# A change to a kernel

A Trainium2 kernel in raw Bass. Each change is traced through the code before it is run; then its result is given, and at the end why.

## The inputs

From the reference program:

~~~python
D_MODEL = 1024
BATCH = 1
SEQ = 1024
DEPTH = 2
GRID_W = 64
CTX_LEN = 256
N_GROUPS = 4
GROUP_W = D_MODEL // N_GROUPS
MIX_W = N_GROUPS * GROUP_W
N_H = 4
HEAD_DIM = GROUP_W // N_H
ROT_DIM = HEAD_DIM // 2
ROPE_THETA = 10000.0
Q_BLOCK = 128
DIFF_QK = HEAD_DIM // 2
MLA_Q_RANK = D_MODEL // 4
MLA_KV_RANK = D_MODEL // 8
MLA_NOPE = HEAD_DIM
MLA_ROPE = ROT_DIM
GLA_DK = HEAD_DIM // 2
GLA_GATE_RANK = 16
GLA_GATE_NORM = 16.0
RET_DK = HEAD_DIM // 2
CHUNK = 64
FFN_HIDDEN = -(-8 * D_MODEL // (3 * 256)) * 256
RMS_EPS = 1e-6
IN_SIZES = (
    N_H * 2 * DIFF_QK, N_H * 2 * DIFF_QK, N_H * HEAD_DIM,
    MLA_Q_RANK, MLA_KV_RANK, MLA_ROPE,
    N_H * GLA_DK, N_H * GLA_DK, N_H * HEAD_DIM, N_H * HEAD_DIM,
    GLA_GATE_RANK, GLA_GATE_RANK,
    N_H * RET_DK, N_H * RET_DK, N_H * HEAD_DIM, N_H * HEAD_DIM,
)
IN_WIDTH = sum(IN_SIZES)
IN_SPLITS = tuple(int(s) for s in np.cumsum(IN_SIZES)[:-1])
kernel_name = 'hybrid_parallel_group_dit_trunk'
def setup_inputs(seed: int = 0) -> dict:
    key = jax.random.key(seed)
    ks = jax.random.split(key, 22)
    def nrm(k, shape, s):
        return jax.random.normal(k, shape, jnp.float32) * s
    eps = 2.0 ** (-5.0 - np.arange(N_H))
    ret_logit = jnp.asarray(np.log((1.0 - eps) / eps).astype(np.float32))
    return {
        'x': nrm(ks[0], (BATCH, SEQ, D_MODEL), 1.0),
        'c': nrm(ks[1], (BATCH, D_MODEL), 1.0),
        'ctx': nrm(ks[2], (BATCH, CTX_LEN, D_MODEL), 1.0),
        'c_ctx': nrm(ks[3], (D_MODEL,), 1.0),
        'ada_w': nrm(ks[4], (DEPTH, D_MODEL, 6 * D_MODEL), 0.5 * D_MODEL ** -0.5),
        'ada_b': nrm(ks[5], (DEPTH, 6 * D_MODEL), 0.02),
        'norm_g': 1.0 + nrm(ks[6], (DEPTH, 4, D_MODEL), 0.02),
        'w_in': nrm(ks[7], (DEPTH, D_MODEL, IN_WIDTH), D_MODEL ** -0.5),
        'diff_lam': nrm(ks[8], (DEPTH, 4, DIFF_QK), 0.1),
        'diff_norm': 1.0 + nrm(ks[9], (DEPTH, HEAD_DIM), 0.02),
        'mla_q_norm': 1.0 + nrm(ks[10], (DEPTH, MLA_Q_RANK), 0.02),
        'mla_kv_norm': 1.0 + nrm(ks[11], (DEPTH, MLA_KV_RANK), 0.02),
        'mla_w_uq': nrm(ks[12], (DEPTH, MLA_Q_RANK, N_H * (MLA_NOPE + MLA_ROPE)), MLA_Q_RANK ** -0.5),
        'mla_w_ukv': nrm(ks[13], (DEPTH, MLA_KV_RANK, N_H * (MLA_NOPE + HEAD_DIM)), MLA_KV_RANK ** -0.5),
        'gla_w_gate': nrm(ks[14], (DEPTH, 2, GLA_GATE_RANK, N_H * GLA_DK), GLA_GATE_RANK ** -0.5),
        'gla_b_gate': nrm(ks[15], (DEPTH, 2, N_H * GLA_DK), 0.1),
        'gla_norm': 1.0 + nrm(ks[16], (DEPTH, HEAD_DIM), 0.02),
        'ret_decay': ret_logit + nrm(ks[17], (DEPTH, 2, N_H), 0.01),
        'ret_norm': 1.0 + nrm(ks[18], (DEPTH, HEAD_DIM), 0.02),
        'w_out': nrm(ks[19], (DEPTH, MIX_W, D_MODEL), MIX_W ** -0.5),
        'ffn_w_in': nrm(ks[20], (DEPTH, D_MODEL, 2 * FFN_HIDDEN), D_MODEL ** -0.5),
        'ffn_w_out': nrm(ks[21], (DEPTH, FFN_HIDDEN, D_MODEL), FFN_HIDDEN ** -0.5),
    }
def setup_inputs(seed=0):
    import zlib
    import numpy as np
    out = dict(_drawn_inputs(seed))
    spreads = {}
    factors = {'diff_lam': 5.914,
     'diff_norm': 8.0,
     'mla_q_norm': 8.0,
     'mla_kv_norm': 8.0,
     'gla_b_gate': 5.286,
     'gla_norm': 8.0,
     'ret_norm': 8.0}
    for name, (base, spread) in spreads.items():
        noise = np.random.default_rng([zlib.crc32(name.encode()), seed]).standard_normal(out[name].shape)
        drawn = base * np.exp(spread * noise) if base else spread * noise
        out[name] = jnp.asarray(drawn.astype(out[name].dtype))
    for name, factor in factors.items():
        out[name] = (out[name] * factor).astype(out[name].dtype)
    return out
~~~

## The kernel

This version passes the check below. Parts that the changes do not touch are left out, as marked.

~~~python
from contextlib import ExitStack
import concourse.bass as bass
from concourse import mybir
F32 = mybir.dt.float32
F32R = mybir.dt.float32r
ALU = mybir.AluOpType
ACT = mybir.ActivationFunctionType
AX = mybir.AxisListType
P = 128
BANK = 512
D = 1024
KD = D // P
CTX, LAT = 256, 1024
N = CTX + LAT
NT = N // P
CT = CTX // P
DEPTH = 2
NH = 4
HD = 64
DK = 32
# ... lines 21 to 44 left out
OUTS = 2 * NH
R_H = 0
R_A = KD * N
R_QKD = R_A
R_GR = R_QKD + 4 * N
R_QM = R_GR + 4 * N
R_KM = R_QM + 4 * N
R_VM = R_KM + 4 * N
R_VD = R_VM + NT * 256
R_GZ = R_VD + NT * 256
# ... lines 55 to 66 left out
def build(nc, t):
    ctx = ExitStack()
    with ctx:
        def sb(name, shape):
            return ctx.enter_context(nc.sbuf_tensor(name, shape, F32))
        made = {}
        def sem(name):
            if name not in made:
                made[name] = ctx.enter_context(nc.semaphore(name))
            return made[name]
        proj = nc.dram_tensor("proj", [N, IN_W], F32).ap()
        att = nc.dram_tensor("att", [N, 512], F32).ap()
        scans = nc.dram_tensor("scans", [N, 512], F32).ap()
# ... lines 80 to 83 left out
        def region(start, *dims, parts=P, dtype=F32):
            size = 1
            for d in dims:
                size *= d
            assert start + size <= ARENA
            key = (start, size, dtype is F32R)
            if key not in placed:
                name = f"{'part' if dtype is F32R else 'region'}_{start}_{size}"
                placed[key] = nc.alloc_sbuf_tensor_at(name, [P, size], dtype, offset=arena_at + 4 * start)
            a = placed[key][0:parts, :]
            if len(dims) == 2:
                a = a.rearrange("p (a b) -> p a b", a=dims[0])
            if len(dims) == 3:
                a = a.rearrange("p (a b c) -> p a b c", a=dims[0], b=dims[1])
            if len(dims) == 4:
                a = a.rearrange("p (a b c d) -> p a b c d", a=dims[0], b=dims[1], c=dims[2])
            return a
        def region_r(start, *dims):
            return region(start, *dims, dtype=F32R)
        psum = ctx.enter_context(nc.psum_tensor("psum", [P, 8 * BANK], F32))
        def bank(b, n=BANK, parts=P):
            return psum[0:parts, b * BANK:b * BANK + n]
        ident = sb("ident", [P, P])
# ... lines 107 to 110 left out
        heads = sb("heads", [P, NH])
# ... lines 112 to 164 left out
        for _n in NORMS:
# ... lines 166 to 170 left out
            _c += (_n["y"] is not None) + (_n["pre"] is not None)
# ... lines 172 to 175 left out
        def blocks(l):
            before = len(spans(0)) if l else 0
            return [(before + j, a, n) for j, (a, n) in enumerate(spans(first_token(l, True)))]
        def back(l, block=None):
            j = 0 if block is None else block[0] - (len(spans(0)) if l else 0) + 1
# ... lines 181 to 183 left out
            if block is None:
# ... lines 185 to 187 left out
        def unit_slots(w_at, block, size):
            second = w_at + 5 * size if block is None else H_HI + 2 * N if block[1] + block[2] == N else w_at
# ... lines 190 to 192 left out
        WF = [[W_AT + (3 * half + i) * KD * P for i in range(3)] for half in range(2)]
# ... lines 194 to 196 left out
        def take(*dims, parts=P):
            size = 1
            for d in dims:
                size *= d
            start = _at[0]
            _at[0] += -(-size // 8) * 8
            return region(start, *dims, parts=parts)
        T_IN = [region(R_H + s * IN_W, IN_W) for s in range(2)]
        T_RD, T_RM, T_RR = take(16, DK), [take(1, DK) for _ in range(2)], take(8, DK)
        T_S = [(take(n, DK), take(n, DK)) for n in (16, 1, 8, NH)]
        T_QN = [take(3, P) for _ in range(2)]
        T_QNT, T_GT = take(3, P), take(P, parts=2 * GR)
        T_G = [region(lam_at + 6 * DK + s * (2 * P + 2 * GR), 2 * P + 2 * GR) for s in range(2)]
        T_MQ, T_MK = take(NH, MQ), take(NH, MQ)
        def in_steps(eng, count, parts):
            lag = max(i for i, _ in parts)
            peeled = lag + lag % 2
            def step(t, s, known):
                for i, part in parts:
                    if known is None or 0 <= known - i < count:
                        part(t - i, (s - i) % 2)
            for t in range(peeled):
                step(t, t % 2, t)
            with eng.Fori(peeled // 2, count // 2) as u:
                for s in range(2):
                    step(2 * u + s, s, None)
            for t in range(count, count + lag):
                step(t, t % 2, t)
# ... lines 225 to 229 left out
        ORDER = list(range(CT - 1, -1, -1)) + list(range(NT - 1, CT - 1, -1))
        CHUNKS = list(range(CC - 1, -1, -1)) + list(range(NC - 1, CC - 1, -1))
        _at[0] = R_VD
        VR = [take(NH, HD) for _ in range(4)]
        QBD = [[take(NH, P)] for _ in range(2)]
        KDTR = [take(2, NH, DK) for _ in range(2)]
# ... lines 236 to 238 left out
        for _s in range(2):
            QBD[_s].append(take(NH, P))
        MB = [take(NH * P) for _ in range(2)]
        SBDG = [take(2, 2, NH, HD) for _ in range(2)]
        KDTG = [take(2, 2, P) for _ in range(2)]
        assert _at[0] <= R_B + 4 * N
        _at[0] = R_B + 4 * N
        SBDR = [take(2, NH, HD) for _ in range(2)]
        MF = [take(NH, P) for _ in range(2)]
        SO = [take(NH * HD) for _ in range(2)]
        RMASK, RTMP = take(NH, P), take(2, NH, P)
        QDR = [take(2, P) for _ in range(2)]
        ST_R = take(NT, 2, HD)
        edge = take(2 * P)
        assert _at[0] <= ARENA
        ST_G = region(R_GZ, NC, 2, HD)
        LOADS = 4 * NT
        _at[0] = R_H
        A_QM = take(NH, P, parts=MQ)
# ... lines 258 to 264 stand in the diff
        A_OUT = region(R_GZ + NH * N, NT, OUTS * HD)
        Q_AT = R_GZ + NH * N + NT * OUTS * HD
        Q_STACK = region_r(Q_AT, 2, NH, P)[0:STACK]
        Q_HI = Q_AT + 2 * NH * P
        assert Q_HI + 2 * N <= ARENA
        K_HI, K_LO = R_H, R_H + 2 * N
        assert _at[0] <= R_A
# ... lines 272 to 320 stand in the diff
            if l == 0:
                out.append(Att(0, CT, 0, CT, 0))
                steps = CT * OUTS
            out.append(Att(CT, NT - CT, NT if l else CT, NT, steps))
            return out
        _at[0] = R_A
        F_HM = [take(D) for _ in range(2)]
        F_G = [take(512) for _ in range(2)]
        F_SG = [take(512) for _ in range(2)]
        F_SQ, F_OUTG = take(D), take(D)
        F_SS, F_RS = take(16), [take(16) for _ in range(2)]
        ADA_ROWS0 = region(R_B, ADA_FIRST * P, parts=2)
        F_ADA = [take(ADA_T, KD, BANK) for _ in range(2)]
        F_ROWS = take(ADA_T * BANK, parts=2)
        def fin_loop(l):
            return (0, NT, 0) if l == 0 else (CT, NT - CT, NT // 2)
# ... lines 337 to 349 left out
        def _(sp):
            for dst, name in ((ident, "c_ident"), (rope, "c_rope"), (heads, "c_heads"), (steps, "c_steps"), (sil_in, "cond")):
# ... lines 352 to 378 left out
            def norm(i):
# ... lines 380 to 387 left out
                if n["y"] is not None:
                    last = n["pre"] is None
# ... lines 390 to 414 left out
            def scan(l):
                tiles = proj.rearrange("(t p) c -> p t c", p=P)
                outs = scans.rearrange("(t p) c -> p t c", p=P)
# ... lines 418 to 427 left out
                def store(m):
                    part, n = m // NT, m % NT
                    if part % 2:
# ... lines 431 to 433 left out
                        sp.dma_start(outs[:, ORDER[n], at:at + 256], SO[r % 2]).then_inc(sem(f"so_out{r % 2}"), 16)
# ... lines 435 to 438 left out
                for m in range(LOADS - 4, LOADS):
                    store(m)
                for r in range(2):
                    sp.wait_ge(sem(f"so_out{r}"), 16 * NT * (l + 1))
                handover("sp", sp)
            def stack(l):
                sp.dma_start(region(R_VD, NT, 256), proj.rearrange("(t p) c -> p t c", p=P)[:, :, COL["dv"]:COL["dv"] + 256]
                             ).then_inc(sem("vd_in"), 16)
                sp.wait_ge(sem("vd_in"), 16 * (l + 1))
                handover("sp", sp)
# ... lines 449 to 455 stand in the diff
                handover("sp", sp)
            def finish(l):
                c0, count, base = fin_loop(l)
                sp.dma_start(F_OUTG, t["out_g"][l].partition_broadcast(P)).then_inc(sem("outg_in"), 16)
                with sp.Fori(0, count // 2) as u:
                    for s in range(2):
                        sp.wait_ge(sem("fin_turned"), 2 * base + 2 * u + s + 1)
                        tok = c0 + 2 * u + s
                        def rows(a):
# ... lines 465 to 470 left out
            def project_back(l, block=None):
                per, kk, _, _, w_at, units, _, _, _ = back(l, block)
                w = t["w_out"] if block is None else t["ffn_out"]
                raw = unit_slots(w_at, block, kk * P)[0]
                alone = int(raw[0] == raw[1])
                with sp.Fori(0, KD // 2) as u:
                    for s in range(2):
                        for j in range(per):
                            slot = j if per == 2 else s
                            sp.wait_ge(sem("wb_ready"), units + per * (2 * u + s) + j + 1 + alone)
                            sp.dma_start(region(raw[slot], kk * P), w[l, 2 * u + s, :, j * kk * P:(j + 1) * kk * P]
                                         ).then_inc(sem(f"wb_in{slot}"), 16)
                handover("sp", sp)
            def hidden(l, block):
                with sp.Fori(0, KH) as u:
                    for half in range(2):
                        sp.wait_ge(sem(f"wf_ready{half}"), block[0] * KH + u + 1)
                        sp.dma_start(region(WF[half][0], KD * P), t["ffn_in"][l, u, half]
                                     ).then_inc(sem(f"wf_in{half}"), 16)
# ... lines 490 to 506 left out
        def _(pe):
            mm = nc.tensor.matmul
            def mm3(out, a, b, start, stop):
                mm(out, a[0], b[0], start=start, stop=False)
                mm(out, a[0], b[1], start=False, stop=False)
                return mm(out, a[1], b[0], start=False, stop=stop)
# ... lines 513 to 515 left out
            def modulation_rows(b, w):
                for k in range(KD):
                    last = mm(bank(b, parts=2), sil[:, 2 * k:2 * k + 2], w[:, k, :], start=(k == 0), stop=(k == KD - 1))
                return last
            def modulation_turn(b, rows, n_m):
                for m in range(n_m):
                    last = nc.tensor.transpose(bank(b)[:, 2 * m:2 * m + 2], rows[:, m * P:(m + 1) * P], ident[0:2, 0:2])
                return last
            def first_modulation():
                pe.wait_ge(sem("sil_ready"), 1)
                for c in range(ADA_FIRST // ADA_M):
                    pe.wait_ge(sem(f"ada0_in{c}"), 16)
                    modulation_rows(c, region(R_H + c * ADA_M * D, KD, BANK)).then_inc(sem("ada0_made"), 1)
# ... lines 529 to 531 left out
            def norm(i):
                n = NORMS[i]
                c0 = n["c0"]
                if n["y"] is not None:
                    for c, w in spans(c0):
                        last = mm(psum[:, c - c0:c - c0 + w], ones[:], region(SQ_SUM, N)[:, c:c + w], start=True, stop=True)
                    last.then_inc(sem("sq_read"), 1)
                if n["pre"] is not None:
                    if n["y"] is not None:
# ... lines 541 to 605 left out
            def scan(l):
# ... lines 607 to 609 left out
                def turn_keys(g, n):
# ... lines 611 to 613 left out
                    elif g:
                        pe.wait_ge(sem("scm_kept"), base + NT - 1 + n)
                    out = bank(at % 2)
                    if g:
                        pe.wait_ge(sem("keys_ready"), l + 1)
                        for d in range(2):
                            last = nc.tensor.transpose(out[:, d * P:(d + 1) * P], E[d][:, KDE, n * P:(n + 1) * P], ident[:])
                    else:
                        last = nc.tensor.transpose(out[:, 0:P], region(R_GR, 4, N)[:, 3, n * P:(n + 1) * P], ident[:])
                    last.then_inc(sem("kt_turned"), 1)
                def increments(g, n):
# ... lines 625 to 631 left out
                    for d in range(2):
                        out = bank(2 + 4 * d + at % 2)
                        for c in range(2 if g else 1):
                            col = c * HD
                            for h in range(NH):
                                keys = KDTG[n % 2][:, c, d, h * DK:(h + 1) * DK] if g else KDTR[n % 2][:, d, h, :]
                                last = mm(out[h * DK:(h + 1) * DK, col:col + HD], keys, VR[m % 4][:, h, :], start=True,
                                          stop=True, skip_group_check=True)
                    last.then_inc(sem("u_made"), 1)
                def scores(g, r):
                    at, tile = NT * g + r, ORDER[r]
                    pe.wait_ge(sem("qbd_ready"), base + at + 1)
                    if g and r == 0:
                        pe.wait_ge(sem("u_fwd"), base + 2 * NT)
                        pe.wait_ge(sem("u_bwd"), base + 2 * NT)
                    if at >= 2:
                        pe.wait_ge(sem("scm_kept"), base + at - 1)
                    for d in range(2 if g else 1):
                        keys = E[d][:, KS] if g else region(R_GR, 4, N)[:, 3]
                        last = mm(bank(2 * d + r % 2), keys[:, tile * P:(tile + 1) * P],
                                  QBD[r % 2][d].rearrange("p h i -> p (h i)"), start=True, stop=True)
                    last.then_inc(sem("sc_made"), 1)
                def outputs(g, r):
                    at, tile = NT * g + r, ORDER[r]
                    m = 2 * NT * g + NT + r
                    out = bank(4 + r % 2, BANK if g else NH * HD)
# ... lines 658 to 662 left out
                    for d in range(2):
# ... lines 664 to 666 left out
                        mm(out, q, state, start=(d == 0), stop=False, skip_group_check=True)
                    pe.wait_ge(sem("scm_joined" if g else "scm_kept"), (NT * l if g else base) + r + 1)
                    wait_values(m)
                    for h in range(NH):
                        v = VR[m % 4][:, h, :]
                        if g:
                            part, v = out.rearrange("p (c h e) -> p c h e", c=2, h=NH)[:, :, h, :], v.unsqueeze(1).to_broadcast([P, 2, HD])
                        else:
                            part = out[:, h * HD:(h + 1) * HD]
                        last = mm(part, MF[r % 2][:, h, :], v, start=False, stop=(h == NH - 1), skip_group_check=True)
                    last.then_inc(sem("so_made"), 1)
                for g in range(2):
                    for n in range(NT + 1):
                        if n < NT:
                            turn_keys(g, n)
                        if n:
                            increments(g, n - 1)
                    for r in range(NT + 1):
                        if r < NT:
                            scores(g, r)
                        if r:
                            outputs(g, r - 1)
# ... lines 689 to 695 stand in the diff
                        if m in (1, 7):
# ... lines 697 to 702 stand in the diff
                            c, j = (2 * h + r - 1) // NH, (2 * h + r - 1) % NH
                            q, k = Q_STACK[:, c, j, :], K_STACK[c][:, j, :]
                        for c, w in (spans(0) if a.nk == NT else [(0, CTX)]):
                            at = 3 * (m % 2) * BANK + c
                            last = mm(psum[:, at:at + w], q, k[:, c:c + w], start=True, stop=True)
                        last.then_inc(sem("scored"), 1)
                    def turn(i, q, p):
                        n = a.step(i, q, p)
                        h = q // 2
                        if p == 0 and q % 2 == 0:
                            pe.wait_ge(sem("exp_done"), a.maps(i, 3 * h) + 1)
                        if p == 0 and q % 2 == 1:
                            pe.wait_ge(sem("maps_joined"), a.heads(i, h) + 1)
                        if begun(n):
                            pe.wait_ge(sem("pt_kept"), n)
                        src = (A_PD if q % 2 else A_PM)[h % 2]
                        first, end = a.pieces[p]
                        for kt in range(first, end):
# ... lines 721 to 744 stand in the diff
            def finish(l):
                c0, count, base = fin_loop(l)
                def modulate(t, s):
                    pe.wait_ge(sem(f"ada_in{s}"), 8 * ADA_T * (t - s) + 16 * ADA_T)
                    pe.wait_ge(sem("rows_kept"), t + 1)
                    for j in range(ADA_T):
                        last = modulation_rows(4 + j, F_ADA[s][:, j])
                    last.then_inc(sem("rows_made"), 1)
                def turn_tile(t, s):
                    T = 2 * base + t
# ... lines 755 to 760 left out
                    for k in range(KD):
                        last = nc.tensor.transpose(bank(2 * s + k // 4)[:, (k % 4) * P:(k % 4 + 1) * P],
                                                   F_HM[s][:, k * P:(k + 1) * P], ident[:])
# ... lines 764 to 766 left out
                in_steps(pe, count, [(1, turn_tile)] + ([(0, modulate)] if l == 0 else []))
                handover("pe", pe)
            def project_back(l, block=None):
                per, kk, src_at, _, w_at, units, chunks, t0, n = back(l, block)
                src = [region_r(at, KD if per == 1 else KH, N if per == 1 else FFN_T) for at in src_at]
                pieces = spans(t0) if per == 1 else [(0, n)]
                first = t0 if per == 1 else 0
                _, hi, lo = unit_slots(w_at, block, kk * P)
                with pe.Fori(0, KD // 2) as u:
                    for s in range(2):
                        for j in range(per):
                            slot = j if per == 2 else s
                            w = [region_r(at, kk, P) for at in (hi[slot], lo[slot])]
                            pe.wait_ge(sem("wb_ready"), units + per * (2 * u + s) + j + 3)
                            if j == 0:
                                pe.wait_ge(sem("yb_kept"), chunks + 2 * u + s + 1)
                            for a, m in pieces:
                                out = psum[:, 3 * s * BANK + a - first:3 * s * BANK + a - first + m]
                                for k in range(kk):
                                    last = mm3(out, [x[:, k, :] for x in w], [x[:, j * kk + k, a:a + m] for x in src],
                                               start=(j == 0 and k == 0), stop=(j == per - 1 and k == kk - 1))
                            last.then_inc(sem("yb_made"), 1)
                handover("pe", pe)
            def hidden(l, block):
                index, t0, n = block
                h = [region_r(at, KD, N) for at in (H_HI, H_LO)]
                with pe.Fori(0, KH) as u:
                    for half in range(2):
                        w = [region_r(at, KD, P) for at in WF[half][1:]]
                        pe.wait_ge(sem(f"wf_ready{half}"), index * KH + u + 2)
                        pe.wait_ge(sem("up_done" if half else "silu_done"), index * KH + u + 1)
                        for k in range(KD):
                            last = mm3(bank(half, n), [x[:, k, :] for x in w], [x[:, k, t0:t0 + n] for x in h],
                                       start=(k == 0), stop=(k == KD - 1))
                        last.then_inc(sem("up_made" if half else "gate_made"), 1)
# ... lines 802 to 818 left out
        def _(act):
# ... lines 820 to 824 left out
            def first_modulation():
                for c in range(ADA_FIRST // ADA_M):
                    act.wait_ge(sem("ada0_made"), c + 1)
                    nc.scalar.copy(ADA_ROWS0[:, c * BANK:(c + 1) * BANK], bank(c, parts=2)
# ... lines 829 to 940 left out
            def scan(l):
# ... lines 942 to 975 left out
                def keep_keys(n):
# ... lines 977 to 982 left out
                    for c in range(2):
                        rows = slice(c * CH, (c + 1) * CH)
                        last = nc.scalar.copy(KDTG[n % 2][rows, c].rearrange("p d k -> p (d k)"),
                                              bank(at % 2, 2 * P)[rows, :])
                    last.then_inc(sem("kdt_made1"), 1)
                def keep_increments(g, n):
                    at = NT * g + n
                    act.wait_ge(sem("u_made"), base + at + 1)
                    if g == 0:
                        if n != CT:
                            nc.scalar.copy(ST_R[:, n - 1 if n else NT - 1, 1, :], bank(6 + at % 2, HD))
                    else:
                        u = bank(6 + at % 2, 2 * HD).rearrange("p (c e) -> p c e", c=2)
                        if n in (0, CT):
                            nc.scalar.copy(ST_G[:, 2 * n, 1, :], u[:, 1, :])
                            if n == 0:
                                nc.scalar.copy(ST_G[:, NC - 1, 1, :], u[:, 0, :])
                        else:
                            nc.scalar.copy(ST_G[:, 2 * n - 1:2 * n + 1, 1, :], u)
                    act.drain().then_inc(sem("u_bwd"), 1)
                def spread_states(g, r):
# ... lines 1004 to 1007 left out
                    elif g == 0:
                        act.wait_ge(sem("zeros_r_set"), l + 1)
                    for h in range(NH):
                        rows = slice(h * DK, (h + 1) * DK)
                        if g:
                            last = nc.scalar.copy(SBDG[r % 2][rows, :, :, h, :],
                                                  ST_G[rows, 2 * tile:2 * tile + 2].rearrange("p c d e -> p d c e"))
                        else:
                            last = nc.scalar.copy(SBDR[r % 2][rows, :, h, :], ST_R[rows, tile])
                    last.then_inc(sem("sbd_ready"), 1)
                def keep_outputs(g, r):
# ... lines 1019 to 1022 left out
                    for c in range(2 if g else 1):
                        rows = slice(c * CH, (c + 1) * CH) if g else slice(0, P)
                        last = nc.scalar.copy(SO[at % 2][rows, :], bank(4 + r % 2)[rows, c * 256:(c + 1) * 256])
# ... lines 1026 to 1049 left out
            def stack(l):
                qk = region(R_QKD, 4, N)
                nc.scalar.copy(region_r(K_HI, 2, N), qk[:, 2:4, :]).then_inc(sem("qk_hi"), 1)
                nc.scalar.copy(region_r(Q_HI, 2, N), qk[:, 0:2, :]).then_inc(sem("qk_hi"), 1)
                act.drain()
                for c in range(2):
                    for j in range(NH):
                        nc.scalar.copy(K_STACK[c][0:DK, j, :], region_r(K_HI, 2, N)[j * DK:(j + 1) * DK, c, :].bitcast(F32))
                handover("act", act)
            def attend(l):
                for a in att_loops(l):
                    def soften(m, i):
                        h, r = m // 3, m % 3
                        act.wait_ge(sem("max_ready"), a.maps(i, m) + 1)
                        out = (A_PM[h % 2], A_PD[h % 2], A_PW)[r]
                        if r < 2 and (begun(i) or h >= 2):
                            act.wait_ge(sem("turned"), a.step(i, 2 * h - 3 + r, 0))
                        if r == 2 and begun(a.heads(i, h)):
                            act.wait_ge(sem("maps_joined"), a.heads(i, h))
                        at = 3 * (m % 2) * BANK
                        activation(out[:, 0:a.nk * P], psum[:, at:at + a.nk * P], ACT.Exp, bias=A_NM[:, m:m + 1],
# ... lines 1071 to 1082 stand in the diff
                        if i is not None:
                            soften(m, i)
                    att_tiles(a.count, act, slot)
                handover("act", act)
            def finish(l):
                c0, count, base = fin_loop(l)
                def square(t, s):
                    T = 2 * base + t
                    act.wait_ge(sem(f"fin_in{s}"), 64 * base + 32 * (t - s) + 64)
                    act.wait_ge(sem("fin_ss"), T + 1)
# ... lines 1093 to 1095 left out
                def rstd(t, s):
                    T = 2 * base + t
                    act.wait_ge(sem("fin_ss"), T + 2)
                    activation(F_RS[s], F_SS, ACT.Ln, scale=1.0 / HD, bias=eps[:, 0:1])
                    act.drain()
                    activation(F_RS[s], F_RS[s], ACT.Exp, scale=-0.5).then_inc(sem("fin_rs"), 1)
                def keep_rows(t, s):
                    act.wait_ge(sem("rows_made"), t + 3)
                    act.wait_ge(sem("rows_turned"), t + 1)
                    nc.scalar.copy(F_ROWS, psum[0:2, 4 * BANK:(4 + ADA_T) * BANK]).then_inc(sem("rows_kept"), 1)
                def keep(t, s):
                    act.wait_ge(sem("fin_turned"), 2 * base + t + 3)
                    for b in range(2):
                        last = nc.scalar.copy(region_r(MIX_HI, KD, NT, P)[:, 4 * b:4 * b + 4, c0 + t, :],
                                              bank(2 * s + b).rearrange("p (j c) -> p j c", j=4))
                    last.then_inc(sem("fin_kept_a"), 1)
                in_steps(act, count, ([(1, keep_rows)] if l == 0 else []) + [(0, square), (0, rstd), (1, keep)])
                handover("act", act)
            def project_back(l, block=None):
                per, kk, _, dst_at, w_at, units, chunks, t0, n = back(l, block)
                raw, hi, _ = unit_slots(w_at, block, kk * P)
                def chunk(c, s, is_first):
                    for j in range(per):
                        m = units + per * c + j
                        slot = j if per == 2 else s
                        act.wait_ge(sem(f"wb_in{slot}"), 8 * (m - slot) + 16)
                        act.wait_ge(sem("yb_made"), m + 1)
                        nc.scalar.copy(region_r(hi[slot], kk * P), region(raw[slot], kk * P)
# ... lines 1124 to 1126 left out
                def keep(c, s):
                    act.wait_ge(sem("sq_added"), chunks + c + 1)
                    act.wait_ge(sem("yb_made"), units + per * (c + 1) + 2)
                    activation(region(SQ_NEW, N)[:, t0:t0 + n], psum[:, 3 * s * BANK:3 * s * BANK + n], ACT.Square
                               ).then_inc(sem("sq_made"), 1)
                    nc.scalar.copy(region(dst_at, KD, N)[:, c, t0:t0 + n], psum[:, 3 * s * BANK:3 * s * BANK + n]
# ... lines 1133 to 1140 left out
            def hidden(l, block):
                index, t0, n = block
                def part(u, half):
                    act.wait_ge(sem(f"wf_in{half}"), 16 * (index * KH + u + 1))
                    act.wait_ge(sem("up_made" if half else "gate_made"), index * KH + u + 1)
                    nc.scalar.copy(region_r(WF[half][1], KD * P), region(WF[half][0], KD * P)
                                   ).then_inc(sem(f"wf_hi{half}"), 1)
# ... lines 1148 to 1151 left out
                def product_part(u):
                    act.wait_ge(sem("up_done"), index * KH + u + 2)
                    nc.scalar.copy(region_r(ACT_HI, KH, FFN_T)[:, u, 0:n], region(ACT_LO, KH, FFN_T)[:, u, 0:n]
# ... lines 1155 to 1182 left out
        def _(dve):
# ... lines 1184 to 1291 left out
            def rotate(out, x, scratch, tok, nh):
                xc, xs = scratch
                half = DK // 2
# ... lines 1295 to 1300 left out
            def prepare(l):
# ... lines 1302 to 1329 left out
                def keep_queries(t, s):
# ... lines 1331 to 1336 left out
                    rotate(T_MQ[:, :, HD:MQ], q[:, :, HD:MQ], T_S[3], t, NH).then_inc(sem("mq_ready"), 1)
# ... lines 1338 to 1344 left out
            def scan(l):
# ... lines 1346 to 1420 left out
                def backward_states(g, r):
                    at = NT * g + r
                    if r == 0:
                        dve.wait_ge(sem("u_bwd"), base + NT * g + CT)
# ... lines 1425 to 1427 left out
                    for k in ((2 * r, 2 * r + 1) if g else (r,)):
                        if k:
                            c, before = order[k], order[k - 1]
                            fall = dec_v[:, 1, before:before + 1] if g else edge[:, P:P + 1]
                            st = ST_G if g else ST_R
                            v.scalar_tensor_tensor(out=st[:, c, 1, :], in0=st[:, before, 1, :], scalar=fall, in1=st[:, c, 1, :],
                                                   op0=ALU.mult, op1=ALU.add)
                            dve.drain()
                    dve.drain().then_inc(sem("states"), 1)
                def mask_scores(g, r):
# ... lines 1438 to 1442 left out
                    if g:
                        v.tensor_tensor(rows, bank(r % 2), seen[0][:], ALU.mult)
                        last = v.tensor_tensor(MB[r % 2], bank(2 + r % 2), seen[1][:], ALU.mult)
                    else:
                        last = v.tensor_tensor(rows, bank(r % 2), RMASK.rearrange("p h i -> p (h i)"), ALU.mult)
# ... lines 1448 to 1474 left out
                for n in range(NT):
                    forward_states(1, n)
                    if n in (1, 3):
                        d = n // 2
                        v.tensor_tensor(E[d][:, KS], E[d][:, KS], gk, ALU.mult).then_inc(sem("ks_ready"), 1)
# ... lines 1480 to 1485 left out
            def stack(l):
                qk = region(R_QKD, 4, N)
# ... lines 1488 to 1490 left out
                rest(region_r(R_QKD, 2, N), qk[:, 0:2, :], region_r(Q_HI, 2, N))
# ... lines 1492 to 1496 left out
            def attend(l):
                for a in att_loops(l):
                    def greatest(m, i):
                        dve.wait_ge(sem("scored"), a.maps(i, m) + 1)
                        at = 3 * (m % 2) * BANK
                        v.tensor_reduce(A_NM[:, m:m + 1], psum[:, at:at + a.nk * P], AX.X, ALU.max, negate=True
                                        ).then_inc(sem("max_ready"), 1)
                    def join_maps(i, h):
                        m = 3 * h + 1
                        dve.wait_ge(sem("exp_done"), a.maps(i, m) + 2)
                        v.reciprocal(A_LR[:, h:h + 1], A_L[:, m + 1:m + 2])
                        dve.drain()
                        v.scalar_tensor_tensor(out=A_SC[:, h:h + 1], in0=A_L[:, m:m + 1], scalar=neg_lam[:, 0:1],
                                               in1=A_LR[:, h:h + 1], op0=ALU.mult, op1=ALU.mult)
                        dve.drain()
# ... lines 1512 to 1534 stand in the diff
                c0, count, base = fin_loop(l)
                dve.wait_ge(sem("outg_in"), 16 * (l + 1))
                v.tensor_scalar(F_OUTG[:, 0:256], F_OUTG[:, 0:256], 1.0 - lambda_init(l), None, ALU.mult)
                dve.drain()
                def sum_squares(t, s):
                    T = 2 * base + t
                    dve.wait_ge(sem("fin_rs"), T + 1)
                    dve.wait_ge(sem("fin_sq"), T + 1)
                    v.tensor_reduce(F_SS, F_SQ.rearrange("p (h d) -> p h d", h=16), AX.X, ALU.add
                                    ).then_inc(sem("fin_ss"), 1)
                def scale(t, s):
# ... lines 1546 to 1548 left out
                    for a, b in ((0, 4), (8, 16)):
                        hv = hm[:, a * HD:b * HD].rearrange("p (h d) -> p h d", d=HD)
                        v.tensor_tensor(hv, hv, F_RS[s][:, a:b].unsqueeze(2).to_broadcast([P, b - a, HD]), ALU.mult)
                    dve.drain()
                    v.tensor_tensor(hm[:, 0:256], hm[:, 0:256], F_OUTG[:, 0:256], ALU.mult)
                    v.tensor_tensor(hm[:, 512:1024], hm[:, 512:1024], F_OUTG[:, 512:1024], ALU.mult)
                    dve.drain()
                    v.tensor_tensor(hm[:, 512:1024], hm[:, 512:1024], F_SG[s], ALU.mult).then_inc(sem("fin_ready"), 1)
# ... lines 1557 to 1567 left out
                in_steps(dve, count, [(1, scale), (2, keep)] + ([(2, keep_columns)] if l == 0 else [])
# ... lines 1569 to 1576 left out
            def project_back(l, block=None):
                per, kk, _, _, w_at, units, chunks, t0, n = back(l, block)
                raw, hi, lo = unit_slots(w_at, block, kk * P)
                total, new = (region(at, N)[:, t0:t0 + n] for at in (SQ_SUM, SQ_NEW))
                def chunk(c, s):
                    for j in range(per):
                        slot = j if per == 2 else s
                        dve.wait_ge(sem("wb_hi"), units + per * c + j + 1)
                        rest(region_r(lo[slot], kk * P), region(raw[slot], kk * P), region_r(hi[slot], kk * P)
# ... lines 1586 to 1599 left out
            def hidden(l, block):
                index, t0, n = block
                def part(u, half):
                    dve.wait_ge(sem(f"wf_hi{half}"), index * KH + u + 1)
                    raw, hi, lo = WF[half]
                    rest(region_r(lo, KD * P), region(raw, KD * P), region_r(hi, KD * P)
                         ).then_inc(sem(f"wf_ready{half}"), 1)
                def product(u):
# ... lines 1608 to 1610 left out
                    v.tensor_tensor(x, region(SILU_AT, n), bank(1, n), ALU.mult).then_inc(sem("up_done"), 1)
# ... lines 1612 to 1637 left out
        def _(pool):
# ... lines 1639 to 1697 left out
            def attend(l):
                for a in att_loops(l):
                    def stack_queries(i, c, is_first):
                        if not is_first:
                            pool.wait_ge(sem("scored"), a.maps(i - 1, 6 + 6 * c))
# ... lines 1703 to 1708 left out
                    def tile(i, is_first):
                        if is_first and a.base:
                            pool.wait_ge(sem("scored"), a.maps(0, 0))
                        stack_queries(i, 0, is_first)
                        if not is_first:
                            pool.wait_ge(sem("scored"), a.maps(i - 1, 10))
# ... lines 1715 to 1755 left out
    both = np.stack([cos, sin], 1).reshape(NT, P, 2, DK)
# ... lines 1757 to 1764 left out
    at = np.arange(CH, dtype=np.float32)
# ... lines 1766 to 1815 left out
~~~

## The check

Each version is built for the chip and then run in the instruction-level simulator with its race detector on. The run must end, and the outputs must be finite and agree with the reference within bounds. A version can fail by a data race, a semaphore race, a deadlock, NaN or inf, wrong values, a read of memory that it has not written, or a refusal by the build. The simulator fills memory that was never written with NaN and refuses most reads of bytes that still belong to an earlier tile.

## Change 1, to the kernel above

~~~diff
--- before.py
+++ after.py
@@ -258,7 +258,8 @@
         A_PM = [take(N) for _ in range(2)]
         A_PD = [take(N) for _ in range(2)]
         A_PW = take(N)
-        A_PT = [take(NT, P) for _ in range(2)]
+        A_PT = [[take(NT, P) for _ in range(2)], [region(R_QKD + (2 + j) * N, NT, P) for j in range(2)]]
+        A_OT = take(P)
         A_NM, A_L, A_RL, A_SC, A_LR = take(MAPS), take(MAPS), take(OUTS), take(NH), take(NH)
         STACK = 3 * DK
         K_STACK = [region_r(at, NH, N)[0:STACK] for at in (R_GR, R_GZ)]
@@ -272,49 +273,65 @@
         TURNED, VALUES = 6, 7
         SLOTS = 3 * NH
         HALVES = 2 * SLOTS
-        TURN_LAG, VALUE_LAG = 5, 6
+        TURN_LAG, VALUE_LAG = 5, 10
+        KEEP_SLOTS, BACK_SLOTS = 7, 9
         PIECES = ((0, 4), (4, 8), (8, NT))
+        PRODUCTS = ((0, 3), (3, 6), (6, 8), (8, NT), None, None)
         def begun(count):
             return not (isinstance(count, int) and count == 0)
         def att_pieces(nk):
             return PIECES if nk == NT else ((0, CT), None, None)
+        def att_products(nk):
+            return PRODUCTS if nk == NT else ((0, CT), None, None, None, None, None)
         def att_tiles(count, eng, slot):
             def tile(i, first):
                 for m in range(SLOTS):
-                    def before(lag, j):
+                    def half(lag, j, per):
                         at = 2 * m + j - lag
                         if at >= 0:
-                            return (i, at // 3, at % 3)
-                        return None if first else (i - 1, (at + HALVES) // 3, (at + HALVES) % 3)
+                            return (i, at // per, at % per)
+                        return None if first else (i - 1, (at + HALVES) // per, (at + HALVES) % per)
+                    def head(lag):
+                        if m % 3 != lag % 3:
+                            return None
+                        if m >= lag:
+                            return (i, (m - lag) // 3)
+                        return None if first else (i - 1, (m - lag) // 3 + NH)
                     joins = None
                     if m % 3 == 0 and (m or not first):
                         joins = (i, m // 3 - 1) if m else (i - 1, NH - 1)
-                    slot(m, i, joins, [before(TURN_LAG, j) for j in range(2)], [before(VALUE_LAG, j) for j in range(2)])
+                    slot(m, i, joins, [half(TURN_LAG, j, 3) for j in range(2)], [half(VALUE_LAG, j, 6) for j in range(2)],
+                         head(KEEP_SLOTS), head(BACK_SLOTS))
             tile(0, True)
             with eng.Fori(1, count) as i:
                 tile(i, False)
-            for m in range(VALUE_LAG // 2):
-                def after(lag, j):
+            for m in range(BACK_SLOTS - 2):
+                def after(lag, j, per):
                     at = 2 * m + j - lag + HALVES
-                    return (count - 1, at // 3, at % 3) if at < HALVES else None
-                slot(m, None, None if m else (count - 1, NH - 1), [after(TURN_LAG, j) for j in range(2)],
-                     [after(VALUE_LAG, j) for j in range(2)])
+                    return (count - 1, at // per, at % per) if at < HALVES else None
+                def head_after(lag):
+                    return (count - 1, (m - lag) // 3 + NH) if m % 3 == lag % 3 and m < lag else None
+                slot(m, None, None if m else (count - 1, NH - 1), [after(TURN_LAG, j, 3) for j in range(2)],
+                     [after(VALUE_LAG, j, 6) for j in range(2)], head_after(KEEP_SLOTS), head_after(BACK_SLOTS))
         class Att:
             def __init__(self, first, count, base, nk, steps):
                 self.first, self.count, self.base, self.nk = first, count, base, nk
                 self.pieces = att_pieces(nk)
+                self.products = att_products(nk)
                 self.per = sum(p is not None for p in self.pieces)
                 self.steps = steps
             def maps(self, i, m):
                 return SLOTS * (self.base + i) + m
             def heads(self, i, h):
                 return NH * (self.base + i) + h
-            def outs(self, i, q):
-                return OUTS * (self.base + i) + q
             def step(self, i, q, p):
                 return self.steps + self.per * (OUTS * i + q) + p
             def has(self, at):
                 return at is not None and self.pieces[at[2]] is not None
+            def multiplies(self, at):
+                return at is not None and self.products[at[2]] is not None
+            def last_product(self, p):
+                return p + 1 == sum(x is not None for x in self.products)
         def att_loops(l):
             out = []
             steps = 0 if l == 0 else (CT + (NT - CT) * len(PIECES)) * OUTS
@@ -449,7 +466,7 @@
             def attend(l):
                 for a in att_loops(l):
                     with sp.Fori(0, a.count) as i:
-                        sp.wait_ge(sem("att_kept"), a.outs(i, OUTS))
+                        sp.wait_ge(sem("att_kept"), a.heads(i, NH))
                         sp.dma_start(att.rearrange("(t p) c -> p t c", p=P)[:, a.first + i, :], A_OUT[:, a.first + i, :]
                                      ).then_inc(sem("att_out"), 16)
                     sp.wait_ge(sem("att_out"), 16 * (a.base + a.count))
@@ -689,7 +706,7 @@
                 handover("pe", pe)
             def attend(l):
                 for a in att_loops(l):
-                    def scores(m, i):
+                    def scores(m, i, backs):
                         h, r = m // 3, m % 3
                         if m == 0:
                             pe.wait_ge(sem("qm_staged"), a.base + i + 1)
@@ -697,6 +714,10 @@
                             pe.wait_ge(sem(f"qd_staged{m // 7}"), a.base + i + 1)
                         if begun(i) or m > 1 or a.base:
                             pe.wait_ge(sem("exp_done"), a.maps(i, m) - 1)
+                        if a.base and not begun(i) and m == 0:
+                            pe.wait_ge(sem("att_kept"), a.heads(0, 0))
+                        if backs:
+                            turn_back(m, *backs)
                         if r == 0:
                             q, k = A_QM[:, h, :], region(R_KM, 4, N, parts=MQ)[:, h, :]
                         else:
@@ -721,24 +742,33 @@
                             last = nc.tensor.transpose(bank(TURNED)[:, (kt - first) * P:(kt - first + 1) * P],
                                                        src[:, kt * P:(kt + 1) * P], ident[:])
                         last.then_inc(sem("turned"), 1)
-                    def values(i, q, p):
-                        pe.wait_ge(sem("pt_kept"), a.step(i, q, p) + 1)
-                        if p == 0 and begun(a.outs(i, q)):
-                            pe.wait_ge(sem("att_kept"), a.outs(i, q))
-                        v = region(R_VD if q % 2 else R_VM, NT, 256)
-                        h = q // 2
-                        for kt in range(*a.pieces[p]):
-                            last = mm(bank(VALUES, HD), A_PT[q % 2][:, kt, :], v[:, kt, h * HD:(h + 1) * HD],
-                                      start=(kt == 0), stop=(kt == a.nk - 1))
-                        if p == a.per - 1:
+                    def values(i, h, p):
+                        first, end = a.products[p]
+                        piece = [j for j, x in enumerate(a.pieces) if x is not None and x[0] < end][-1]
+                        pe.wait_ge(sem("pt_kept"), a.step(i, 2 * h + 1, piece) + 1)
+                        if p == 0 and begun(a.heads(i, h)):
+                            pe.wait_ge(sem("ot_kept"), a.heads(i, h))
+                        for kt in range(first, end):
+                            for w, at in ((1, R_VD), (0, R_VM)):
+                                v = region(at, NT, 256)[:, kt, h * HD:(h + 1) * HD]
+                                last = mm(bank(VALUES, P)[(1 - w) * HD:(2 - w) * HD, :], v, A_PT[h % 2][w][:, kt, :],
+                                          start=(kt == 0), stop=(kt == a.nk - 1), skip_group_check=True)
+                        if a.last_product(p):
                             last.then_inc(sem("pv_made"), 1)
-                    def slot(m, i, joins, turns, products):
+                    def turn_back(m, i, h):
+                        pe.wait_ge(sem("ot_kept"), a.heads(i, h) + 1)
+                        at = (3 * (m % 2) + 2) * BANK + 2 * P
+                        nc.tensor.transpose(psum[:, at:at + P], A_OT, ident[:]).then_inc(sem("turned_back"), 1)
+                    def slot(m, i, joins, turns, products, keeps, backs):
                         if i is not None:
-                            scores(m, i)
+                            scores(m, i, backs)
+                        elif backs:
+                            pe.wait_ge(sem("exp_done"), a.maps(a.count, 0))
+                            turn_back(m, *backs)
                         for j in range(2):
                             if a.has(turns[j]):
                                 turn(*turns[j])
-                            if a.has(products[j]):
+                            if a.multiplies(products[j]):
                                 values(*products[j])
                     att_tiles(a.count, pe, slot)
                 handover("pe", pe)
@@ -1071,12 +1101,20 @@
                                    accum_out=A_L[:, m:m + 1]).then_inc(sem("exp_done"), 1)
                     def keep_turned(i, q, p):
                         act.wait_ge(sem("turned"), a.step(i, q, p) + 1)
-                        if p == 0 and (begun(i) or q > 1 or a.base):
-                            act.wait_ge(sem("pv_made"), a.outs(i, q) - 1)
+                        h = q // 2
+                        if p == 0 and (begun(i) or h > 1 or a.base):
+                            act.wait_ge(sem("pv_made"), a.heads(i, h) - 1)
                         first, end = a.pieces[p]
-                        nc.scalar.copy(A_PT[q % 2][:, first:end, :].rearrange("p a b -> p (a b)"),
+                        nc.scalar.copy(A_PT[h % 2][q % 2][:, first:end, :].rearrange("p a b -> p (a b)"),
                                        bank(TURNED, (end - first) * P)).then_inc(sem("pt_kept"), 1)
-                    def slot(m, i, joins, turns, products):
+                    def keep_values(i, h):
+                        act.wait_ge(sem("pv_made"), a.heads(i, h) + 1)
+                        if begun(a.heads(i, h)):
+                            act.wait_ge(sem("turned_back"), a.heads(i, h))
+                        nc.scalar.copy(A_OT, bank(VALUES, P)).then_inc(sem("ot_kept"), 1)
+                    def slot(m, i, joins, turns, products, keeps, backs):
+                        if keeps:
+                            keep_values(*keeps)
                         for at in turns:
                             if a.has(at):
                                 keep_turned(*at)
@@ -1512,23 +1550,24 @@
                         first, other = A_PD[h % 2][:, 0:a.nk * P], A_PW[:, 0:a.nk * P]
                         v.scalar_tensor_tensor(out=first, in0=other, scalar=A_SC[:, h:h + 1], in1=first, op0=ALU.mult,
                                                op1=ALU.add).then_inc(sem("maps_joined"), 1)
-                    def keep_values(i, q):
-                        h = q // 2
-                        rl, m = A_RL[:, q:q + 1], 3 * h + q % 2
-                        v.reciprocal(rl, A_L[:, m:m + 1])
+                    def keep_values(m, i, h):
+                        v.reciprocal(A_RL[:, 2 * h:2 * h + 2], A_L[:, 3 * h:3 * h + 2])
                         dve.drain()
-                        dve.wait_ge(sem("pv_made"), a.outs(i, q) + 1)
-                        at = h * HD if q % 2 else (NH + h) * HD
-                        v.tensor_scalar(A_OUT[:, a.first + i, at:at + HD], bank(VALUES, HD), rl, None, ALU.mult
-                                        ).then_inc(sem("att_kept"), 1)
-                    def slot(m, i, joins, turns, products):
+                        dve.wait_ge(sem("turned_back"), a.heads(i, h) + 1)
+                        back = (3 * (m % 2) + 2) * BANK + 2 * P
+                        for w in range(2):
+                            at = h * HD if w else (NH + h) * HD
+                            last = v.tensor_scalar(A_OUT[:, a.first + i, at:at + HD],
+                                                   psum[:, back + (1 - w) * HD:back + (2 - w) * HD],
+                                                   A_RL[:, 2 * h + w:2 * h + w + 1], None, ALU.mult)
+                        last.then_inc(sem("att_kept"), 1)
+                    def slot(m, i, joins, turns, products, keeps, backs):
+                        if backs:
+                            keep_values(m, *backs)
                         if i is not None:
                             greatest(m, i)
                         if joins:
                             join_maps(*joins)
-                        for at in products:
-                            if a.has(at) and at[2] == a.per - 1:
-                                keep_values(*at[:2])
                     att_tiles(a.count, dve, slot)
                 handover("dve", dve)
             def finish(l):
~~~

### Trace

1. Hunks in order.
   - Buffers: `A_PT` becomes two pairs, one taken in R_H and one at `R_QKD + (2 + j) * N`; `A_OT = take(P)` is new.
   - Scheduler: `VALUE_LAG` 5,6 becomes 5,10; `KEEP_SLOTS, BACK_SLOTS = 7, 9`; `PRODUCTS` gives six half-slots a head; the epilogue runs 7 slots.
   - `Att`: `products`, `multiplies`, `last_product` come in, and `outs` goes.
   - SP: `att_kept` is now counted per head.
   - PE scores: a wait on `att_kept` at loop start, then `turn_back` ahead of the matmuls.
   - PE values: v is stationary, `A_PT` moving, into bank 7 partitions 0-63 and 64-127; `ot_kept` wait, `pv_made` per head; `turn_back` into `(3 * (m % 2) + 2) * BANK + 2 * P`.
   - ACT: `keep_turned` uses pairs; `keep_values` copies bank 7 to `A_OT`.
   - DVE: `keep_values(m, i, h)` reads the turned block from PSUM.

2. Space in R_H, whose limit is R_A = 8*1280 = 10240 words. A_QM 512, A_PM 2560, A_PD 2560, A_PW 1280, first A_PT pair 2560, A_OT 128, then with MAPS = 12 the small ones 16+16+8+8+8. The sum is 9656 words, or 38624 bytes against 40960, so the assert holds.

3. Does the second A_PT pair overwrite live data? It covers R_QKD+2N to R_QKD+4N, the raw key half. `rest(region_r(R_QKD, 2, N), ...)` puts the low query part in the first 2N only. ACT reads `qk[:, 2:4, :]` during `stack`, and K_STACK is filled from K_HI. K_STACK begins at R_GR = R_QKD+4N. `handover("act", act)` ends the phase. Some splitting lines are left out, but no printed attend line reads raw keys. No fault shows here.

4. Slot arithmetic. Turn (q,p) sits at half 3q+p+5; product (h,p) sits at half 6h+p+10. For h=0: the odd map's pieces turn at halves 8, 9, 10; products (0,3), (3,6), (6,8), (8,10) run at 10, 11, 12, 13 and ask for pieces 0, 1, 1, 2. Each is turned by half 10, and the `pt_kept` wait names that piece. The last product is in slot 6, ACT keeps in slot 7, PE turns back in slot 9. Next-tile slots: m=1 keeps head (1-7)//3+4 = 2, m=4 keeps 3; m=0,3,6 turn back 1,2,3. The epilogue's `range(7)` includes m=6. For the context loop only p=0 is a product, and `last_product(0)` is true. Counts agree.

5. Can it deadlock? PE values(h) begins at slot 3h+5 and needs `ot_kept` for h-1, which ACT gives at slot 3h+4 from `pv_made` of PE slot 3h+3. ACT's keep of h at slot 3h+7 needs `turned_back` of h-1, issued at PE slot 3h+6. PE `turn_back` at 3h+9 needs ACT slot 3h+7, whose earlier softens need scores no later than 3h+6. No edge points forward in slots.

6. Pair reuse: turn of (2h,0) is kept at slot 3h+2 and waits `pv_made` >= heads(i,h)-1, meaning head h-2 has finished. That product ended at half 6h+1, so A_PT[h % 2] is free. A_OT: ACT rewrites it only after `turned_back` >= heads(i,h), which means h-1 has been read.

7. Bank 7 groups: the w=1 matmul writes partitions 0-63 and w=0 writes 64-127, each with its own start at kt=0. The Trainium skill's PSUM page says a first matmul clears bits per bank and written quadrant, and that groups in different quadrants are independent. The interleaved accumulation is sound. Output start partition 64 is a legal column tile.

8. Values: turning A_OT [128,128] gives columns 0-63 = diff and 64-127 = MLA. DVE reads `back + (1 - w) * HD` and writes `h * HD` for w=1, `(NH + h) * HD` for w=0, as before. `A_L[:, 3 * h:3 * h + 2]` holds sums of maps 3h and 3h+1; join_maps(h) on DVE already waited on their exps. The next write of A_L column 3h comes from the exp twelve slots later, behind `max_ready`, which DVE issues after this read. `dve.drain()` follows the reciprocal.

9. SP waits `a.heads(i, NH)`, i.e. 4 for the first tile and 8 for the second. `att_kept` is raised once per head, on the second write. Consistent.

10. The turned block in PSUM. For m=9, m % 2 = 1: scores use columns 3*512 to 3*512+1280, banks 3, 4 and columns 0-255 of bank 5. The block is at `(3 + 2) * 512 + 256`, columns 256-383 of bank 5. Bytes are disjoint, but the bank and all four quadrants are shared. On PE the order is `exp_done` >= maps(i,m)-1, `turn_back(m)`, then score matmuls; with nk = NT the span list reaches columns 1024-1279, so one score matmul writes bank 5.

11. DVE does `dve.wait_ge(sem("turned_back"), a.heads(i, h) + 1)` and then two reads of bank 5. Is the PE score write held until those reads end? The waits printed in scores are staging, `exp_done` for m-2 and earlier, and `att_kept` only under `a.base and not begun(i) and m == 0`. None covers slot 9, nor slots 0, 3, 6 of a later tile. `max_ready(m)` follows the score, so it cannot hold it. The PE write and the DVE read are unordered.

12. Could PE's order make it harmless? Two 64-column reads probably finish while PE is in the first two score banks, but that is timing, not an edge; a late DVE lets the write overlap. The Trainium skill's PSUM page says two engines in one bank and quadrant at once collide, even at disjoint columns, and that guarding must be by bank rather than address.

13. Where it occurs: the context loop has `[(0, CTX)]`, so scores touch only bank 0 or 3, and bank 2 or 5 stays clear. In the second loop it arises at m=9 of the first tile (bank 5), then m=0 and 6 (bank 2) and m=3 (bank 5) of the next. In the epilogue no scores follow, and the `att_kept` wait protects the next loop's start. That wait covers exactly this kind of sharing between loops, leaving the steady state open.

14. Older readers of that bank: Exp(m-2) is done before `turn_back(m)`, and Exp(m) waits `max_ready(m)`, which DVE raises after its block reads. Those close.

15. Weighing: slots, counts, layout, space and accumulation all hold. The only open item is DVE reading the turned block while PE writes scores into the same bank with no ordering line. The remaining doubt is whether the detector works by bank or by bytes, since the bytes are disjoint. The forecast is a PSUM bank conflict in the first latent tile.

Verdict before the run: it fails with a data race (chance of passing: 42 in 100).

### Result

The version failed with a data race.

~~~text
PsumBankConflict: PSUM bank conflict (core 0): DVE READ(psum) and the earlier PE WRITE(psum) both use PSUM bank 5, partitions 0-31, and nothing orders them: the earlier instruction is PE instruction #2865 and engine DVE is only synchronized with PE instructions through #2862.
Prior Instruction I-3267 :  PE Matmult out=[dt.float32@psum_set+2560:[[4096, 128], [1, 256]]] in=[dt.float32@region_25600_5120_2931_set+4864:[[5120, 96], [1, 256]], dt.float32@region_0_512_111_set+384:[[512, 96], [1, 128]]] start_tensor_calc=True stop_tensor_calc=True tile_size=(128, 128) tile_position=(0, 0)  update:S[scored]++1
Current Instruction I-12411 : DVE TensorScalarPtr wait:S[turned_back]>=9 out=[dt.float32@region_40960_5120_129_set+1280:[[5120, 128], [1, 64]]] in=[dt.float32@psum_set+2880:[[4096, 128], [1, 64]], dt.float32@region_9632_8_124_set:[[8, 128], [1, 1]]] op0=AluOpType.mult reverse0=False op1=AluOpType.bypass reverse1=False apply_transpose=False is_tensor_scalar_addr=False is_scalar_tensor_tensor=False is_tensor_tensor_scan=False negate_second_output=False 
~~~

## Trying a fix

Steps 10 and 11 found this: `turned_back` 9 admits the DVE read at 2880 while PE instruction #2865 writes bank 5 from 2560. The third score piece needs `att_kept` for the block just turned; only that piece shares its bank, in slots 0, 3, 6 and 9 alike.

~~~diff
--- before.py
+++ after.py
@@ -726,4 +726,6 @@
                         for c, w in (spans(0) if a.nk == NT else [(0, CTX)]):
                             at = 3 * (m % 2) * BANK + c
+                            if backs and c == 2 * BANK:
+                                pe.wait_ge(sem("att_kept"), a.heads(*backs) + 1)
                             last = mm(psum[:, at:at + w], q, k[:, c:c + w], start=True, stop=True)
                         last.then_inc(sem("scored"), 1)
~~~

The increment of `att_kept` follows both DVE reads, so the wait orders them before the score write. No cycle arises: `keep_values` precedes `greatest(m, i)` and needs only the transpose already issued and earlier slots. Context tiles have no third piece; the epilogue's reuse of bank 2 is ordered through `maps_joined`. What remains is a fault in left-out lines, perhaps over the second `A_PT` pair, that the first error hid. Chance of passing: 86 in 100.

The patched version passed the check.

The conflict in bank 5 is gone and no second fault showed; the patched version was not run on a chip. The patch cures the fault: PE's third score piece now follows both DVE reads. It gives up the overlap of that piece with the reads, and PE's later work in the slot waits behind it. The same wait ahead of the first piece would also serve, holding two pieces that share no bank with the block.

## Why change 1 failed

The rule is from the Trainium skill's page on PSUM: two engines on one bank and quadrant at the same time conflict even at disjoint columns.

Before the change PE's score lines were safe: turned and value tiles used banks 6 and 7, and `att_kept` guarded bank 7.

A chip is exposed too: by that page an overlap raises an error and the read mostly returns wrong data.

The trace in hindsight. Steps 10 and 11 decided it, and step 13 named the slot of the first report. The doubt in step 15 is settled: the check goes by bank, not by bytes. Step 12's "probably finish" was a guess about timing and decided nothing. Step 3 rested partly on left-out splitting lines. The failing run stopped before the later slots m=0, 3 and 6; in the patched version the same wait orders them as well.

To carry over. When a change parks a result in the unused half of a PSUM bank, check that the reader is ordered against every access, read or write, by another engine to the same quadrants of that bank, including matmuls issued right after the instruction whose semaphore the reader waits on.
